# A change to a kernel

A Trainium2 kernel in Tile. Each change is traced through the code before it is run; then its result is given, and at the end why.

## The inputs

From the reference program:

~~~python
D_MODEL = 1024
BATCH = 1
SEQ = 2048
DEPTH = 1
DEC_BATCH = 1
DEC_SEQ = 64
PAST_LEN = 256
CHUNK = 64
Q_BLOCK = 128
MLA_HEADS = 8
MLA_NOPE = 64
MLA_ROPE = 32
MLA_QK = MLA_NOPE + MLA_ROPE
MLA_V = 64
MLA_Q_RANK = 384
MLA_KV_RANK = 256
ROPE_THETA = 10000.0
GLA_HEADS = 4
GLA_DK = 64
GLA_DV = 128
GLA_GATE_RANK = 16
GLA_TAU = 16.0
MIX_WIDTH = MLA_HEADS * MLA_V + GLA_HEADS * GLA_DV
FFN_DIM = 2816
CONV_W = 3
EPS = 1e-6
COL_SIZES = (MLA_Q_RANK, MLA_KV_RANK, MLA_ROPE, GLA_HEADS * GLA_DK, GLA_HEADS * GLA_DK,
             GLA_HEADS * GLA_DV, GLA_GATE_RANK, GLA_HEADS * GLA_DV)
IN_COLS = (MLA_Q_RANK + MLA_KV_RANK + MLA_ROPE + 2 * GLA_HEADS * GLA_DK
           + GLA_HEADS * GLA_DV + GLA_GATE_RANK + GLA_HEADS * GLA_DV)
kernel_name = 'hybrid_mla_gla_convffn_stream_step'
_drawn_inputs = setup_inputs
def setup_inputs(seed: int = 0) -> dict:
    key = jax.random.key(seed)
    ks = list(jax.random.split(key, 32))
    def nrm(i, shape, s=1.0):
        return jax.random.normal(ks[i], shape, jnp.float32) * s
    def gain(i, n):
        return 1.0 + nrm(i, (DEPTH, n), 0.02)
    return {
        'x_prompt': nrm(0, (BATCH, SEQ, D_MODEL)),
        'x_sample': nrm(1, (DEC_BATCH, DEC_SEQ, D_MODEL)),
        'c_prompt': nrm(2, (BATCH, D_MODEL)),
        'c_sample': nrm(3, (DEC_BATCH, D_MODEL)),
        'cache_ckv': nrm(4, (DEPTH, DEC_BATCH, PAST_LEN, MLA_KV_RANK)),
        'cache_kpe': nrm(5, (DEPTH, DEC_BATCH, PAST_LEN, MLA_ROPE)),
        'state_gla': nrm(6, (DEPTH, DEC_BATCH, GLA_HEADS, GLA_DK, GLA_DV)),
        'state_ffn_conv': nrm(7, (DEPTH, DEC_BATCH, CONV_W - 1, FFN_DIM)),
        'w_ada': nrm(8, (DEPTH, D_MODEL, 6 * D_MODEL), 0.5 * D_MODEL ** -0.5),
        'b_ada': nrm(9, (DEPTH, 6 * D_MODEL), 0.02),
        'g_norm1': gain(10, D_MODEL),
        'w_in': nrm(11, (DEPTH, D_MODEL, IN_COLS), D_MODEL ** -0.5),
        'g_qa': gain(12, MLA_Q_RANK),
        'w_uq': nrm(13, (DEPTH, MLA_Q_RANK, MLA_HEADS * MLA_QK), MLA_Q_RANK ** -0.5),
        'g_qn': gain(14, MLA_QK),
        'g_kva': gain(15, MLA_KV_RANK),
        'w_ukv': nrm(16, (DEPTH, MLA_KV_RANK, MLA_HEADS * (MLA_NOPE + MLA_V)), MLA_KV_RANK ** -0.5),
        'g_kn': gain(17, MLA_QK),
        'w_a2': nrm(18, (DEPTH, GLA_GATE_RANK, GLA_HEADS * GLA_DK), GLA_GATE_RANK ** -0.5),
        'b_a2': nrm(19, (DEPTH, GLA_HEADS * GLA_DK), 0.1),
        'g_gla': gain(20, GLA_DV),
        'w_out': nrm(21, (DEPTH, MIX_WIDTH, D_MODEL), MIX_WIDTH ** -0.5),
        'g_norm2': gain(22, D_MODEL),
        'w_up': nrm(23, (DEPTH, D_MODEL, 2 * FFN_DIM), D_MODEL ** -0.5),
        'w_conv': nrm(24, (DEPTH, CONV_W, FFN_DIM), CONV_W ** -0.5),
        'b_conv': nrm(25, (DEPTH, FFN_DIM), 0.02),
        'w_down': nrm(26, (DEPTH, FFN_DIM, D_MODEL), FFN_DIM ** -0.5),
    }
def setup_inputs(seed=0):
    import zlib
    import numpy as np
    out = dict(_drawn_inputs(seed))
    spreads = {}
    factors = {'cache_ckv': 3.493,
     'cache_kpe': 6.719,
     'g_qa': 8.0,
     'w_uq': 3.264,
     'g_qn': 8.0,
     'g_kva': 3.025,
     'g_kn': 8.0,
     'g_gla': 8.0,
     'g_norm2': 2.818,
     'b_conv': 8.0}
    for name, (base, spread) in spreads.items():
        noise = np.random.default_rng([zlib.crc32(name.encode()), seed]).standard_normal(out[name].shape)
        drawn = base * np.exp(spread * noise) if base else spread * noise
        out[name] = __import__('jax').numpy.asarray(drawn.astype(out[name].dtype))
    for name, factor in factors.items():
        out[name] = (out[name] * factor).astype(out[name].dtype)
    return out
~~~

## The kernel

This version passes the check below. Parts that the changes do not touch are left out, as marked.

~~~python
from contextlib import ExitStack
import numpy as np
import concourse.bacc as _bacc
import concourse.bass as bass
import concourse.tile as tile
from concourse import mybir
from concourse._compat import with_exitstack
from concourse.bass_utils import run_bass_kernel_spmd as _run
F32 = mybir.dt.float32
F32R = mybir.dt.float32r
BF16 = mybir.dt.bfloat16
U8 = mybir.dt.uint8
# ... lines 13 to 17 left out
P = 128
D = 1024
KD = D // P
SEQ = 2048
SMP = 64
PAST = 256
NT = SEQ // P
TOK = SEQ + SMP
KEYS = SEQ + PAST + SMP
# ... lines 27 to 29 left out
ROPE = 32
QK = NOPE + ROPE
QR = 384
KVR = 256
GH = 4
GDK = 64
GDV = 128
GR = 16
FF = 2816
NF = FF // P
EPS = 1e-6
SCALE = QK ** -0.5
C_KV = QR
C_GQ = QR + KVR + ROPE
C_GV = C_GQ + 512
C_LR = C_GV + 512
IN_COLS = C_LR + GR + 512
LEVELS = (64, 32, 16, 8, 4, 2, 1)
AHEAD = 2
# ... lines 49 to 55 stand in the diff
    tc: tile.TileContext,
    x_prompt, x_sample, c_prompt, c_sample, cache_ckv, cache_kpe, state_gla, state_ffn_conv,
    w_ada, b_ada, g_norm1, w_in, g_qa, w_uq, g_qn, g_kva, w_ukv, g_kn, w_a2, b_a2, g_gla,
    w_out, g_norm2, w_up, w_conv, b_conv, w_down,
    c_ident, c_fold, c_rope, c_sums, c_masks, c_hide,
    y_prompt, y_sample, ckv_prompt, kpe_prompt, gla_prompt, conv_prompt,
    ckv_sample, kpe_sample, gla_sample, conv_sample,
):
    nc = tc.nc
    V, S, G, T, Q = nc.vector, nc.scalar, nc.gpsimd, nc.tensor, nc.sync
    cst = ctx.enter_context(tc.tile_pool(name="cst", bufs=1))
    dr = ctx.enter_context(tc.tile_pool(name="dr", bufs=1, space=DRAM))
    ps = ctx.enter_context(tc.tile_pool(name="ps", bufs=8, space=PSUM))
    sm = ctx.enter_context(tc.tile_pool(name="sm", bufs=4))
    def bank():
        return ps.tile([P, 512], F32, tag="bank", name="bank")
    def const(shape, name, dt=F32):
        return cst.tile(shape, dt, tag=name, name=name)
    def split(hi, lo, src, hi_eng="act", lo_eng=None):
        if hi_eng == "act":
            S.copy(hi, src)
        else:
            V.tensor_copy(hi, src)
        (lo_eng or V).tensor_tensor(lo, src, hi.bitcast(F32), op=ALU.subtract)
    def mm3(out, lhs, rhs, first, last):
        pairs = ((lhs[0], rhs[0]), (lhs[0], rhs[1]), (lhs[1], rhs[0]))
        for i, (a, b) in enumerate(pairs):
            T.matmul(out, a, b, start=first and i == 0, stop=last and i == 2)
    def rsqrt(dst, src, scale, bias, n, w):
        m = sm.tile([P, w], F32, tag=f"ms{w}", name="ms")
        V.tensor_scalar(m[:n], src, scale, bias, op0=ALU.mult, op1=ALU.add)
        G.tensor_tensor(dst, m[:n], mhalf[:n, :w], op=ALU.pow)
    ident = const([P, P], "ident")
    Q.dma_start(ident, c_ident)
    mhalf = const([P, 8], "mhalf")
    G.memset(mhalf, -0.5)
    hT_d = [dr.tile([P, KD, P if t < NT else SMP], F32, tag=f"hTd{t}", name=f"hT_d{t}") for t in range(NT + 1)]
    qT_d = dr.tile([HM, QK, TOK], F32, tag="qTd", name="qT_d")
    kT_d = dr.tile([HM, QK, KEYS], F32, tag="kTd", name="kT_d")
    v_d = dr.tile([HM, P, NKT, 64], F32, tag="vd", name="v_d")
    mix_d = [dr.tile([512 if g < 4 else SMP, D], F32, tag=f"mixd{g}", name=f"mix_d{g}") for g in range(5)]
    x1_d = dr.tile([TOK, D], F32, tag="x1d", name="x1_d")
    comb_d = [dr.tile([P, 8, 4, 64], F32, tag=f"combd{t}", name=f"comb_d{t}") for t in range(4, NT)]
# ... lines 99 to 105 stand in the diff
        n, c0 = ((16, 0), (21, 16))[i]
        pt = bank()
        T.transpose(pt[:, :n], rows[i], ident[:n, :n])
        V.tensor_copy(cols[:, c0:c0 + n], pt[:, :n])
# ... lines 110 to 115 stand in the diff
    with tc.issue_after(silu.ins):
        S.preload_act_table_set("natural_log_exp_and_others")
    ones2 = const([P, 2, 2], "ones2", F32R)
    onesf = const([P, 2, 2], "onesf")
    V.memset(onesf, 0.0)
    for s in range(2):
        V.memset(onesf[:, s, s:s + 1], 1.0)
    V.tensor_copy(ones2, onesf)
    gqk_col = const([QK, 1], "gqk_col")
    fold = const([P, 64], "fold")
    def gains(pool):
        rows.append(pool.tile([21, P], F32, tag="rows1", name="rows1", bufs=1))
        V.memset(rows[1], 0.0)
        Q.dma_start(rows[1][0:8], as_rows(g_norm1))
        Q.dma_start(rows[1][8:16], as_rows(g_norm2))
        Q.dma_start(rows[1][16:19], as_rows(g_qa))
        Q.dma_start(rows[1][19:20, :NOPE], g_qn[:, :NOPE])
        Q.dma_start(rows[1][20:21, :NOPE], g_kn[:, :NOPE])
        Q.dma_start(fold, c_fold)
# ... lines 135 to 137 left out
        V.scalar_tensor_tensor(gqk_col[:NOPE], cols[:NOPE, 35:36], SCALE, cols[:NOPE, 36:37],
                               op0=ALU.mult, op1=ALU.mult)
        yield
    mod_a = [const([P, KD, 2], f"mod_a{i}") for i in range(2)]
    mod_b = [const([P, KD, 2], f"mod_b{i}") for i in range(2)]
    def ada_bias(pool, ci):
        bb = pool.tile([2, 512], F32, tag="ada_b", name="ada_b", bufs=2)
        Q.dma_start(bb, b_ada[:, ci * 512:(ci + 1) * 512].partition_broadcast(2))
# ... lines 146 to 150 left out
    def ada_rows(pool, ci, po, bb):
        mod, half = divmod(ci, 2)
        row = pool.tile([2, 512], F32, tag="ada_r", name="ada_r", bufs=2)
        V.tensor_tensor(row, po[:2, :], bb, op=ALU.add)
        if mod in (2, 5):
            Q.dma_start(gate_d[mod // 3, :, half * 512:(half + 1) * 512], row)
# ... lines 157 to 159 left out
        pc = bank()
        for j in range(4):
            T.transpose(pc[:, 2 * j:2 * j + 2], row[:, j * P:(j + 1) * P], ident[:2, :2])
        src = pc[:, :8].rearrange("p (j s) -> p j s", s=2)
        ks = slice(half * 4, half * 4 + 4)
        if is_scale:
            gcol = cols[:, 16 + 8 * i + half * 4:16 + 8 * i + half * 4 + 4]
            for s in range(2):
                V.scalar_tensor_tensor(mod_a[i][:, ks, s], src[:, :, s], 1.0, gcol, op0=ALU.add, op1=ALU.mult)
        else:
            V.tensor_copy(mod_b[i][:, ks, :], src)
    def ada_first(pool, mod):
        bbs = [ada_bias(pool, 2 * mod + i) for i in range(2)]
        ws = []
        for k in range(KD):
            w = stage(pool)
            Q.dma_start(w, w_ada[k * P:(k + 1) * P, mod * D:(mod + 1) * D])
            ws.append(w)
        yield
        po = [bank(), bank()]
        for k in range(KD):
            for i in range(2):
                T.matmul(po[i][:2, :], cs[:, k, :], ws[k][:, i * 512:(i + 1) * 512], start=k == 0, stop=k == KD - 1)
        yield
        gens_ = [ada_rows(pool, 2 * mod + i, po[i], bbs[i]) for i in range(2)]
# ... lines 185 to 187 left out
        run(*gens_)
    def stage(pool):
        return pool.tile([P, D], F32, tag="wst", name="wst", bufs=10)
    def ada_later(pool, cis):
        for ci in cis:
            bb = ada_bias(pool, ci)
            acc_ = [pool.tile([P, 512], F32, tag=f"ada_acc{s}", name=f"ada_acc{s}") for s in range(2)]
            for k in range(KD):
                w = ada_w(pool, ci, k, 4)
                for s in range(2):
                    if k == 0:
                        V.tensor_scalar(acc_[s], w, cs[:, k, s:s + 1], None, op0=ALU.mult)
                    else:
                        V.scalar_tensor_tensor(acc_[s], w, cs[:, k, s:s + 1], acc_[s], op0=ALU.mult, op1=ALU.add)
# ... lines 202 to 204 left out
            po = bank()
            for s in range(2):
                parts = [pool.tile([P, 512], F32R, tag="wst", name=f"ada_p{i}", bufs=4) for i in range(2)]
                split(*parts, acc_[s], lo_eng=G)
                for i in range(2):
                    T.matmul(po[:2, :], ones2[:, s, :], parts[i], start=s + i == 0, stop=s + i == 2)
            yield from ada_rows(pool, ci, po, bb)
            yield
    def run(*gens):
        for g in gens:
            for _ in g:
                pass
    def norm_rows(pool, x, n, bufs=1):
        junk = pool.tile([P, D], BF16, tag="junk", name="junk", bufs=1)
        ss = sm.tile([P, 1], F32, tag="ss", name="ss")
        S.activation(junk[:n], x[:n], AF.Square, accum_out=ss[:n])
        r = sm.tile([P, 1], F32, tag="r", name="r")
        rsqrt(r[:n], ss[:n], 1.0 / D, EPS, n, 1)
        xn = pool.tile([P, D], F32, tag="xn", name="xn", bufs=bufs)
        V.tensor_scalar(xn[:n], x[:n], r[:n], None, op0=ALU.mult)
        return xn
    def modulate_T(xn, n, i, seq, hT):
        for half in range(2):
            pt = bank()
            for j in range(4):
                k = half * 4 + j
                T.transpose(pt[:, j * n:(j + 1) * n], xn[:n, k * P:(k + 1) * P], ident[:n, :n])
            for j in range(4):
                k = half * 4 + j
                a, b = mod_a[i][:, k, seq:seq + 1], mod_b[i][:, k, seq:seq + 1]
                if j % 2:
                    S.activation(hT[:, k, :n], pt[:, j * n:(j + 1) * n], AF.Identity, scale=a, bias=b)
                else:
                    V.tensor_scalar(hT[:, k, :n], pt[:, j * n:(j + 1) * n], a, b, op0=ALU.mult, op1=ALU.add)
    c_g = ctx.enter_context(ExitStack())
    G_COLS = ((1024, 272), (0, 512), (512, 512), (1296, 256))
    w_g = {}
    def alloc_wg(pool, c, ks):
        w = G_COLS[c][1]
        for i in range(2):
            t_ = pool.tile([P, len(ks), w], F32R, tag=f"w_g{c}_{ks[0]}_{i}", name=f"w_g{c}_{ks[0]}_{i}")
            for j, k in enumerate(ks):
                w_g[c, k, i] = t_[:, j]
    def load_wg(pool, c, k, bufs):
        c0, w = G_COLS[c]
        s = pool.tile([P, 512], F32, tag="wst", name="wst", bufs=bufs)
        Q.dma_start(s[:, :w], w_in[k * P:(k + 1) * P, C_GQ + c0:C_GQ + c0 + w])
        split(w_g[c, k, 0], w_g[c, k, 1], s[:, :w])
    b_ = {}
    wh = None
    def gla_tile(t, n, seq, src, pos0, tok0):
        hT = wh.tile([P, KD, P], F32, tag="hT", name="hT")
        Q.dma_start(hT[:, :, :n], hT_d[t])
        hs = [wh.tile([P, KD, P], F32R, tag=f"hs{i}", name=f"hs{i}", bufs=2) for i in range(2)]
        split(hs[0][:, :, :n], hs[1][:, :, :n], hT[:, :, :n])
        yield "load"
        pr = {}
        def proj(c, k0, k1):
            c0, w = G_COLS[c]
            if k0 == 0:
                pr[c] = bank()
            for k in range(k0, k1):
                mm3(pr[c][:n, :w], [hs[i][:, k, :n] for i in range(2)],
                    [w_g[c, k, i] for i in range(2)], k == 0, k == KD - 1)
# ... lines 269 to 273 left out
        og = b_.get("wk", wh).tile([P, 512], F32, tag="og", name="og")
# ... lines 275 to 282 left out
        wk = b_["wk"]
        pt = bank()
# ... lines 285 to 315 left out
        pt = bank()
# ... lines 317 to 323 left out
        a_sb = b_["att"][2 if seq else t % 2]
# ... lines 325 to 355 left out
        gate = sg.rearrange("p (h e) -> p h e", e=GDV)
# ... lines 357 to 379 left out
        po = [bank(), bank()]
# ... lines 381 to 422 left out
        for dst, src, w in ((sums, c_sums, 3), (masks, c_masks, 4)):
# ... lines 424 to 429 left out
    with ExitStack() as c1:
        w1 = c1.enter_context(tc.tile_pool(name="w1", bufs=1))
        st = c1.enter_context(tc.tile_pool(name="st1", bufs=2))
        wk = c1.enter_context(tc.tile_pool(name="wk1", bufs=1))
        c_u = c1.enter_context(ExitStack())
        wu = c_u.enter_context(tc.tile_pool(name="wu", bufs=1))
# ... lines 436 to 450 left out
        def heads_T(src, n, dst_dram, tok0, scale):
            o = wk.tile([QK, HM, P], F32, tag="headT", name="headT", bufs=1)
            for half in range(2):
                pt = bank()
# ... lines 455 to 466 left out
        def keys(ckv, kpe, n, tab, kt):
# ... lines 468 to 475 left out
            pt = bank()
# ... lines 477 to 481 left out
            po = [bank(), bank()]
# ... lines 483 to 511 left out
        def mla_tile(t, n, seq, src, pos0, tok0):
# ... lines 513 to 552 left out
            pt = bank()
# ... lines 554 to 592 left out
        with tc.tile_pool(name="st0", bufs=2, side="right") as st0:
# ... lines 594 to 644 left out
        for t in range(len(tiles) + 2):
            at = lambda i: gens[i] if 0 <= i < len(tiles) else iter(())
# ... lines 647 to 679 left out
    def after_projections():
        nonlocal wr
        wr = c_r.enter_context(tc.tile_pool(name="wr", bufs=2, side="right"))
        for i in range(2):
            kk0.append(wr.tile([QK + 4, KEYS], F32R, tag=f"kk0_{i}", name=f"kk0_{i}", bufs=1))
            qq0.append(wr.tile([QK + 4, 512], F32R, tag=f"qq0_{i}", name=f"qq0_{i}", bufs=1))
        hide = []
        for i in range(2):
            hide.append(wr.tile([QK + 4, 512], F32, tag="qkst", name="hide", bufs=2))
# ... lines 689 to 707 left out
        for c0 in range(0, KEYS, 512):
# ... lines 709 to 727 left out
    def unit(h, kk, vv, tok0, nq, qn, key0, widths, masked):
# ... lines 729 to 734 left out
        def scores(i, c):
            w = widths[i]
            nt = -(-w // P)
# ... lines 738 to 743 left out
            po = bank()
            qs = [qq[j][:QK, i * qn:(i + 1) * qn] for j in range(2)]
            ks = [kk[j][:QK, key0 + a:key0 + b] for j in range(2)]
            rows = QK + 4 if masked and c == nch - 1 else QK
# ... lines 748 to 765 left out
        def turn(j):
# ... lines 767 to 769 left out
            pt = bank()
# ... lines 771 to 791 left out
        def close():
            oT = wk.tile([P, 512], F32, tag="oT", name="oT", bufs=1)
            S.copy(oT[:, :nq * qn], box["o"][:, :nq * qn])
            l = sm.tile([P, 4], F32, tag="l", name="l")
            V.tensor_reduce(l[:qn, :nq], ls[:qn, :nq, :nch], axis=AX.X, op=ALU.add)
            rl = sm.tile([P, 4], F32, tag="rl", name="rl")
            V.reciprocal(rl[:qn, :nq], l[:qn, :nq])
            box["c"] = oT, rl
        def finish():
# ... lines 801 to 804 left out
            ob = wk.tile([P, 4, 64], F32, tag="ob", name="ob")
# ... lines 806 to 849 left out
    def stream_values():
        late = []
# ... lines 852 to 874 left out
    with ExitStack() as c2:
# ... lines 876 to 884 left out
        wk = c2.enter_context(tc.tile_pool(name="wk2", bufs=1))
        for i in range(3):
            V.memset(att[i], 0.0)
        G.memset(ke, 0.0)
        G.memset(qe, 0.0)
# ... lines 890 to 894 left out
        b_.update(wk=wk, att=att, e=e, ke=ke, kl7=kl7, qe=qe, q0=q0, st=(st_p, st_s))
        gens = gla
        ada = ada_later(wk, range(4, 12))
        for t in range(len(tiles) + 1):
            g = gens[t] if t < len(tiles) else iter(())
            prev = gens[t - 1] if t else iter(())
            nxt = gens[t + 1] if t + 1 < len(tiles) else iter(())
# ... lines 902 to 906 left out
            if t == len(tiles):
                fill = lambda: step(tail.pop(0)) if tail else None
# ... lines 909 to 912 left out
            for _ in range(2):
# ... lines 914 to 920 left out
            for _ in range(4):
                if t != NT or _ < AHEAD // 2:
# ... lines 923 to 925 left out
                step(ada) if _ % 2 else None
# ... lines 927 to 929 left out
            if t == NT:
                for _ in range(AHEAD, KD, 2):
                    step(g)
                c_g.close()
                first_head = after_projections()
                tail = [first_head if c == "h" else s_steps for c in TAIL]
        run(first_head, ada)
# ... lines 937 to 939 left out
    c4 = ctx.enter_context(ExitStack())
    w3 = c4.enter_context(tc.tile_pool(name="w3", bufs=1))
    w_o = [[w3.tile([P, D], F32R, tag=f"w_o{i}_{k}", name=f"w_o{i}_{k}") for i in range(2)] for k in range(KD)]
    gt, wk4, h2 = {}, None, {}
    def out_tile(t, n, seq, src, pos0, tok0):
        mx = w3.tile([P, D], F32, tag="mx", name="mx", bufs=1)
        Q.dma_start(mx[:n], mix_d[tok0 // 512][tok0 % 512:tok0 % 512 + n])
        yield "load"
        wk = wk4
        if t in (0, 4, NT):
            gt[seq] = gate_rows(wk, 0, seq, "gate")
        x = wk.tile([P, D], F32, tag="x", name="x", bufs=1)
        Q.dma_start(x[:n], src)
        mT = [wk.tile([P, KD, P], F32R, tag=f"mT{i}", name=f"mT{i}", bufs=2) for i in range(2)]
        for half in range(2):
            pt = bank()
            for j in range(4):
                k = half * 4 + j
                T.transpose(pt[:, j * n:(j + 1) * n], mx[:n, k * P:(k + 1) * P], ident[:n, :n])
            hs_ = slice(half * 4, half * 4 + 4)
            split(mT[0][:, hs_, :n], mT[1][:, hs_, :n], pt[:, :4 * n].rearrange("p (j t) -> p j t", t=n))
        yield "mT"
        po = [bank(), bank()]
        for k in range(KD):
            for c in range(2):
                mm3(po[c][:n], [mT[i][:, k, :n] for i in range(2)],
                    [w_o[k][i][:, c * 512:(c + 1) * 512] for i in range(2)], k == 0, k == KD - 1)
        yield "proj"
        x1 = wk.tile([P, D], F32, tag="x1", name="x1", bufs=1)
        for c in range(2):
            cc = slice(c * 512, (c + 1) * 512)
            V.tensor_tensor(x1[:n, cc], po[c][:n], gt[seq][:n, cc], op=ALU.mult)
        V.tensor_tensor(x1[:n], x1[:n], x[:n], op=ALU.add)
        Q.dma_start(x1_d[tok0:tok0 + n], x1[:n])
# ... lines 974 to 977 left out
        for kh in range(2):
            pt = bank()
            for j in range(4):
                k = kh * 4 + j
                T.transpose(pt[:, j * n:(j + 1) * n], xn[:n, k * P:(k + 1) * P], ident[:n, :n])
            for j in range(4):
                k = kh * 4 + j
                a, b = mod_a[1][:, k, seq:seq + 1], mod_b[1][:, k, seq:seq + 1]
                dst = comb[:, kh:kh + 3:2, j, :hn]
                v = pt[:, j * n:(j + 1) * n].rearrange("p (y c) -> p y c", y=2)
                if j % 2:
                    S.activation(dst, v, AF.Identity, scale=a, bias=b)
                else:
                    V.tensor_scalar(dst, v, a, b, op0=ALU.mult, op1=ALU.add)
        c_ = lambda s: comb[:, s, :, :hn]
        G.tensor_tensor(c_(4), c_(2), c_(0), op=ALU.subtract)
        G.tensor_tensor(c_(5), c_(3), c_(4), op=ALU.subtract)
        G.tensor_tensor(c_(6), c_(3), c_(2), op=ALU.subtract)
        G.tensor_tensor(c_(7), c_(1), c_(5), op=ALU.subtract)
        if t < 4 or seq:
            c0 = 64 * (4 if seq else t)
            for m, s in PRODUCTS:
                split(h2[m][0][:, :, c0:c0 + hn], h2[m][1][:, :, c0:c0 + hn], c_(s), lo_eng=G if m > 4 else V)
        else:
            Q.dma_start(comb_d[t - 4], comb)
        yield "done"
    otiles = tiles[:4] + tiles[NT:] + tiles[4:NT]
    outs = [out_tile(*ti) for ti in otiles]
    with ExitStack() as c3:
        wk = c3.enter_context(tc.tile_pool(name="wk3", bufs=2))
        LEAD = 12.0
        c3.enter_context(tc.manual_schedule(engines={mybir.EngineType.PE,mybir.EngineType.Activation}))
        more = True
        while more:
            blocked = exps and alive[0] >= NPR
            if not blocked and (ta * 0.86 / 0.64 <= tb + LEAD or not ready and not open_[0]):
                d = next(s_steps, None)
                more = d is not None
                ta += d or 0.0
            else:
                tb += next(v_steps) or 0.0
        next(outs[0])
        for _ in range(2):
            while next(v_steps) is not None:
                pass
            for _ in range(8):
                next(v_steps)
    c_r.close()
    c5 = ctx.enter_context(ExitStack())
    hp = c5.enter_context(tc.tile_pool(name="hp", bufs=1, side="right"))
    def moving(m):
        h2[m] = [hp.tile([P, 4, HW], F32R, tag=f"h2_{m}_{i}", name=f"h2_{m}_{i}") for i in range(2)]
    for m, s in PRODUCTS:
        moving(m)
    def gate_rows(pool, g, s, tag):
        o = pool.tile([P, D], F32, tag=tag, name="gate", bufs=1)
        Q.dma_start(o, gate_d[g, s:s + 1].partition_broadcast(P))
        return o
# ... lines 1036 to 1075 stand in the diff
            pt = bank()
            T.transpose(pt[:, :n], src[:n], ident[:n, :n])
            V.tensor_copy(dst.rearrange("p j f -> p (j f)"), pt[:, :n])
        g2.append(gate_rows(fw, 1, 0, "gate"))
    with ExitStack() as c6:
        wk = wk4 = c6.enter_context(tc.tile_pool(name="wk4", bufs=2, side="right"))
        next(outs[0])
        for t in range(len(tiles) + 1):
            g = outs[t] if t < len(tiles) else iter(())
            prev = outs[t - 1] if t else iter(())
            nxt = outs[t + 1] if t + 1 < len(tiles) else iter(())
            next(nxt, None)
            next(g, None)
            if t == 0:
                next(g)
# ... lines 1091 to 1249 stand in the diff
    ident = np.eye(P, dtype=np.float32)
    fold = np.concatenate([np.eye(64, dtype=np.float32)] * 2, 0)
    inv = (np.float32(1.0) / (np.float32(10000.0) ** (np.arange(16, dtype=np.float32) / np.float32(16)))).astype(np.float32)
    ang = np.arange(SEQ, dtype=np.float32)[:, None] * inv[None, :]
    c, s = np.cos(ang), np.sin(ang)
    rope = np.concatenate([c, c, -s, s], 1).astype(np.float32)
    u = np.arange(P)[:, None]
    c = np.arange(P)[None, :]
    sums = np.zeros((P, 9, P), np.float32)
    masks = np.zeros((P, 8, P), np.float32)
    sums[:, 0] = u <= c
    sums[:, 8] = u > c
    for l, h in enumerate(LEVELS):
        blk, first = c // (2 * h), (c % (2 * h)) < h
        ref = blk * 2 * h + h - 1
        sums[:, 1 + l] = np.where(first, (u > c) & (u <= ref), (u > ref) & (u <= c))
        masks[:, l] = (u // (2 * h) == blk) & ((u % (2 * h)) < h) & ~first
    masks[:, 7] = u == c
    hide = np.zeros((2, 4, 512), np.float32)
# ... lines 1269 to 1271 left out
    return {"c_ident": ident, "c_fold": fold, "c_rope": rope, "c_sums": sums, "c_masks": masks, "c_hide": hide}
OUTS = {
    "y_prompt": (SEQ, D), "y_sample": (SMP, D), "ckv_prompt": (SEQ, KVR), "kpe_prompt": (SEQ, ROPE),
    "gla_prompt": (GH, GDK, GDV), "conv_prompt": (2, FF), "ckv_sample": (SMP, KVR), "kpe_sample": (SMP, ROPE),
    "gla_sample": (GH, GDK, GDV), "conv_sample": (2, FF),
}
def _build(arrays):
    nc = _bacc.Bacc("TRN2", target_bir_lowering=False, num_devices=1)
    aps = {n: nc.dram_tensor(n, a.shape, mybir.dt.from_np(a.dtype), kind="ExternalInput").ap()
# ... lines 1281 to 1287 left out
def _arrays(inputs):
    out = {}
    for n, a in inputs.items():
# ... lines 1291 to 1293 left out
        elif n in ("cache_ckv", "cache_kpe", "state_gla", "state_ffn_conv"):
# ... lines 1295 to 1299 left out
def kernel(**inputs):
# ... lines 1301 to 1303 left out
    lead = {"y_prompt": 1, "y_sample": 1}
    return tuple(np.asarray(res[n]).reshape((1,) * lead.get(n, 2) + OUTS[n]) for n in OUTS)
~~~

## The check

Each version is built for the chip and then run in the instruction-level simulator with its race detector on. The run must end, and the outputs must be finite and agree with the reference within bounds. A version can fail by a data race, a semaphore race, a deadlock, NaN or inf, wrong values, a read of memory that it has not written, or a refusal by the build. The simulator fills memory that was never written with NaN and refuses most reads of bytes that still belong to an earlier tile. Tile gives a tile its slot at its first write; tiles of one tag take their slots in the order in which the code first writes them, while other ready work may be reordered; a deadlock over slots is found when the kernel is built. The race detector takes semaphore waits and drains, with what follows from them, as order. Queue order serves between TensorE's matmuls and transposes, except in the row-tile case below; on another engine it does not order a compute instruction's write after an earlier compute instruction's read, whatever the distance. It also counts as data races, when nothing orders them, two engines on one PSUM bank and 32-partition quadrant, reads included; two matmuls from different row tiles of one tiling mode into one bank and quadrant; and two Pool instructions in which different Q7 cores both read or both write the same 16 partitions, the cores being counted from each operand's start partition. A wait on an engine's compute instruction covers its earlier compute instructions. Most reads of SBUF or PSUM bytes last written under another tensor's name are refused, padding included.

## Change 1, to the kernel above

~~~diff
--- before.py
+++ after.py
@@ -49,7 +49,7 @@
 TAIL = 'hhhsshss'
 PASSES = ((0, 4, True), (4, 6, False), (10, 6, False))
 HW = 384
-PRODUCTS = ((1, 0), (6, 5), (5, 4), (7, 6), (2, 1), (3, 3), (4, 7))
+PRODUCTS = ((1, 0), (6, 5), (2, 1), (5, 4), (3, 3), (7, 6), (4, 7))
 @with_exitstack
 def kernel_body(
     ctx: ExitStack,
@@ -99,7 +99,8 @@
     gate_d = dr.tile([2, 2, D], F32, tag="gated", name="gate_d")
     tiles = [(t, P, 0, x_prompt[t * P:(t + 1) * P], t * P, t * P) for t in range(NT)]
     tiles.append((NT, SMP, 1, x_sample, PAST, SEQ))
-    rows = [const([16, P], "rows0")]
+    c_0 = ExitStack()
+    rows = [c_0.enter_context(tc.tile_pool(name="r0", bufs=1)).tile([16, P], F32, tag="rows0", name="rows0")]
     as_rows = lambda a: a.rearrange("o (k p) -> (o k) p", p=P)
     cols = const([P, 37], "cols")
     def rows_to_cols(i):
@@ -110,6 +111,7 @@
     Q.dma_start(rows[0][0:8], as_rows(c_prompt))
     Q.dma_start(rows[0][8:16], as_rows(c_sample))
     rows_to_cols(0)
+    c_0.close()
     cs = const([P, KD, 2], "cs")
     for s in range(2):
         silu = S.activation(cs[:, :, s], cols[:, 8 * s:8 * s + 8], AF.Silu)
@@ -1036,40 +1038,35 @@
     c7 = ctx.enter_context(ExitStack())
     fw = fcol = hist = None
     g2 = []
-    def stationary(f):
-        raw = []
-        for c0 in (f * P, FF + f * P):
-            s = fw.tile([P, KD, P], F32, tag="fst", name="fst", bufs=3)
-            Q.dma_start(s, w_up[:, c0:c0 + P].rearrange("(k p) f -> p k f", p=P))
-            raw.append(s)
-        sd = fw.tile([P, D], F32, tag="fst", name="fst", bufs=3)
-        Q.dma_start(sd, w_down[f * P:(f + 1) * P])
-        a11, a12, a21, a22 = raw[0][:, :4], raw[0][:, 4:], raw[1][:, :4], raw[1][:, 4:]
-        s1, s2, s3, s4 = [fw.tile([P, 4, P], F32, tag="sraw", name="sraw", bufs=5) for _ in range(4)]
-        G.tensor_tensor(s1, a21, a22, op=ALU.add)
-        G.tensor_tensor(s2, s1, a11, op=ALU.subtract)
-        G.tensor_tensor(s3, a11, a21, op=ALU.subtract)
-        G.tensor_tensor(s4, a12, s2, op=ALU.subtract)
-        src = {1: a11, 2: a12, 3: s4, 4: a22, 5: s1, 6: s2, 7: s3}
-        wd = [fw.tile([P, D], F32R, tag=f"wd{i}", name=f"wd{i}", bufs=2) for i in range(2)]
-        out = {"d": wd}
-        yield out
-        for n, (m, s) in enumerate(PRODUCTS):
-            out[m] = [fw.tile([P, 4, P], F32R, tag=f"wu{m}_{i}", name=f"wu{m}_{i}") for i in range(2)]
-            split(*out[m], src[m], lo_eng=G if m in (3, 5, 6) else V)
-            if n == 3:
-                split(*wd, sd)
-            yield out
+    def load_rows(f):
+        s = fw.tile([P, D], F32, tag="fst", name="fst", bufs=4)
+        Q.dma_start(s, w_down[f * P:(f + 1) * P])
+        return s
+    def load_cols(c0):
+        s = fw.tile([P, KD, P], F32, tag="fst", name="fst", bufs=4)
+        Q.dma_start(s, w_up[:, c0:c0 + P].rearrange("(k p) f -> p k f", p=P))
+        return s
+    def two(tag, shape=(P, 4, P), bufs=1):
+        return [fw.tile(list(shape), F32R, tag=f"{tag}{i}", name=f"{tag}{i}", bufs=bufs) for i in range(2)]
+    def block_sum(raw, n):
+        a11, a12, a21, a22 = raw["a"][:, :4], raw["a"][:, 4:], raw["g"][:, :4], raw["g"][:, 4:]
+        raw[n] = s = fw.tile([P, 4, P], F32, tag="sraw", name="sraw", bufs=4)
+        x, y, op = {5: (a21, a22, ALU.add), 6: (raw.get(5), a11, ALU.subtract),
+                    7: (a11, a21, ALU.subtract), 3: (a12, raw.get(6), ALU.subtract)}[n]
+        G.tensor_tensor(s, x, y, op=op)
+    def block(raw, m):
+        return {1: lambda: raw["a"][:, :4], 2: lambda: raw["a"][:, 4:], 4: lambda: raw["g"][:, 4:]}.get(
+            m, lambda: raw[m])()
     def ffn_start():
         nonlocal fw, fcol, hist
         c4.close()
         fw = c7.enter_context(tc.tile_pool(name="fw", bufs=1))
         fcol = fw.tile([P, 4, NF], F32, tag="fcol", name="fcol")
         hist = fw.tile([P, 2, NF], F32, tag="hist", name="hist")
-        fr = fw.tile([4 * NF, P], F32, tag="sraw", name="fr", bufs=5)
+        fr = fw.tile([4 * NF, P], F32, tag="sraw", name="fr", bufs=4)
         Q.dma_start(fr[:3 * NF], w_conv.rearrange("j (f p) -> (j f) p", p=P))
         Q.dma_start(fr[3 * NF:], b_conv.rearrange("j (f p) -> (j f) p", p=P))
-        fh = fw.tile([4 * NF, P], F32, tag="sraw", name="fh", bufs=5)
+        fh = fw.tile([4 * NF, P], F32, tag="sraw", name="fh", bufs=4)
         Q.dma_start(fh[:2 * NF], state_ffn_conv.rearrange("j (f p) -> (j f) p", p=P))
         yield
         for src, dst, n in ((fr, fcol, 4 * NF), (fh, hist, 2 * NF)):
@@ -1091,159 +1088,245 @@
             if t == len(tiles) - 1:
                 start = ffn_start()
                 next(start)
-                weights = stationary(0)
-                w_f = next(weights)
+                raws = [{"a": load_cols(i * P), "g": load_cols(FF + i * P)} for i in range(2)]
+                for m in (5, 6, 7, 3):
+                    block_sum(raws[0], m)
             next(prev, None)
             next(nxt, None)
             if t == len(tiles):
-                run(start, weights)
+                run(start)
+                w_f = {}
+                for m, s in PRODUCTS:
+                    w_f[m] = two(f"wu{m}_")
+                    split(*w_f[m], block(raws[0], m), lo_eng=G if m in (3, 5, 6, 7) else V)
             next(prev, None)
     with ExitStack() as c8:
         wk = c8.enter_context(tc.tile_pool(name="wk5", bufs=1))
         halo = wk.tile([P, NF, 2], F32, tag="halo", name="halo")
         cout = [wk.tile([P, 2, NF], F32, tag=f"cout{s}", name=f"cout{s}") for s in range(2)]
-        def up(f, w, t0, nt, smp, behind):
-            np_ = nt * P
-            hp_ = nt * 64
-            cols_ = hp_ + (32 if smp else 0)
-            a_sb = wk.tile([P, 772], F32, tag="a_sb", name="a_sb")
-            if t0 == 0:
-                V.memset(a_sb[:, 0:2], 0.0)
-            else:
-                V.tensor_copy(a_sb[:, 0:2], halo[:, f, :])
+        acc = []
+        steps = [(p, f) for p in range(len(PASSES)) for f in range(NF)]
+        events = []
+        def at(t, fn, *args):
+            events.append((t, len(events), fn, args))
+        def parts(a, y, off, nt, smp):
+            np_, hp_ = nt * P, nt * 64
+            out = [(slice(0, hp_), a[:, off:off + np_].rearrange("p (t y c) -> p t y c", y=2, c=64)[:, :, y])]
             if smp:
-                V.tensor_copy(a_sb[:, np_ + 2:np_ + 4], hist[:, :, f])
-            def parts(a, y, off, gap):
-                out = [(slice(0, hp_), a[:, off:off + np_].rearrange("p (t y c) -> p t y c", y=2, c=64)[:, :, y])]
-                if smp:
-                    o = off + np_ + gap + 32 * y
-                    out.append((slice(hp_, hp_ + 32), a[:, o:o + 32].unsqueeze(1)))
-                return out
-            def cols3(a, s):
-                n = s.stop - s.start
-                return a[:, s].rearrange("p (t c) -> p t c", c=min(n, 64))
-            def product(m, b, first=True):
+                o = off + np_ + 2 + 32 * y
+                out.append((slice(hp_, hp_ + 32), a[:, o:o + 32].unsqueeze(1)))
+            return out
+        def cols3(a, s):
+            return a[:, s].rearrange("p (t c) -> p t c", c=min(s.stop - s.start, 64))
+        def slot(n, base, w, raw, raw_next, behind):
+            p, f = steps[n]
+            t0, nt, smp = PASSES[p]
+            cols_ = nt * 64 + (32 if smp else 0)
+            tot = nt * P + (SMP + 2 if smp else 0)
+            mm = 12 * (cols_ / 2.4 + 13) / 1000
+            o = {}
+            w_next = {}
+            seq = [1, 6, 2, 5, "d", 3, "d", 7, "d", 4] + ["d"] * 8
+            end, t = {}, base
+            def product(m, s, bank_of, first):
+                if first:
+                    o[bank_of] = bank()
+                b = o[bank_of]
                 for k in range(4):
                     for i, j in ((0, 0), (0, 1), (1, 0)):
                         T.matmul(b[:, :cols_], w[m][i][:, k], h2[m][j][:, k, :cols_],
                                  start=first and k + i + j == 0, stop=k == 3 and i == 1, skip_group_check=not first)
-                behind(m)
+            where = {1: ("b1", True), 6: ("b6", True), 2: ("b1", False), 5: ("b5", True), 3: ("b5", False),
+                     7: ("b7", True), 4: ("b7", False)}
+            for x in seq:
+                if x == "d":
+                    if behind:
+                        t = behind.pop(0)(t)
+                else:
+                    at(t, product, x, 0, *where[x])
+                    t = end[x] = t + mm
+            after = t
+            behind.clear()
             def keep(name, b):
-                o = wk.tile([P, HW], F32, tag=name, name=name)
-                S.copy(o[:, :cols_], b[:, :cols_])
-                return o
-            b1, b6 = bank(), bank()
-            product(1, b1)
-            m1 = keep("m1", b1)
-            product(6, b6)
-            u2 = m1
-            V.tensor_tensor(u2[:, :cols_], m1[:, :cols_], b6[:, :cols_], op=ALU.add)
-            b5 = bank()
-            product(5, b5)
-            m5 = keep("m5", b5)
-            b7 = bank()
-            product(7, b7)
-            m7 = keep("m7", b7)
-            G.tensor_tensor(m7[:, :cols_], m7[:, :cols_], u2[:, :cols_], op=ALU.add)
-            G.tensor_tensor(m5[:, :cols_], m5[:, :cols_], m7[:, :cols_], op=ALU.add)
-            c22 = m5
-            product(2, b1, False)
-            for s, v in parts(a_sb, 0, 2, 2):
-                S.copy(v, cols3(b1, s))
-            product(3, b5, False)
-            for s, v in parts(a_sb, 1, 2, 2):
-                V.tensor_tensor(v, cols3(u2, s), cols3(b5, s), op=ALU.add)
-            cv = wk.tile([P, 768], F32, tag="cv", name="cv")
-            segs = [(0, np_, 0)] + ([(np_, SMP, 2)] if smp else [])
+                o[name] = wk.tile([P, HW], F32, tag=name, name=name)
+                S.copy(o[name][:, :cols_], o[b][:, :cols_])
+            def add_bank(b):
+                V.tensor_tensor(o["m1"][:, :cols_], o["m1"][:, :cols_], o[b][:, :cols_], op=ALU.add)
+            def sum_kept(a, b):
+                G.tensor_tensor(o[a][:, :cols_], o[a][:, :cols_], o[b][:, :cols_], op=ALU.add)
+            def border():
+                a = o["a"] = wk.tile([P, 772], F32, tag="a_sb", name="a_sb")
+                if t0 == 0:
+                    V.memset(a[:, 0:2], 0.0)
+                else:
+                    V.tensor_copy(a[:, 0:2], halo[:, f, :])
+                if smp:
+                    V.tensor_copy(a[:, nt * P + 2:nt * P + 4], hist[:, :, f])
+            def first_half():
+                for s, v in parts(o["a"], 0, 2, nt, smp):
+                    S.copy(v, cols3(o["b1"], s))
+            def second_half():
+                for s, v in parts(o["a"], 1, 2, nt, smp):
+                    V.tensor_tensor(v, cols3(o["m1"], s), cols3(o["b5"], s), op=ALU.add)
+            def border_out():
+                e = nt * P
+                V.tensor_copy(halo[:, f, :] if t0 + nt < NT else cout[0][:, :, f], o["a"][:, e:e + 2])
+                if smp:
+                    V.tensor_copy(cout[1][:, :, f], o["a"][:, tot:tot + 2])
             col = lambda j: fcol[:, j, f:f + 1]
-            for s, n, o in segs:
-                v, a = cv[:, s:s + n], a_sb[:, s + o:s + o + n + 2]
-                V.tensor_scalar(v, a[:, :n], col(0), col(3), op0=ALU.mult, op1=ALU.add)
-                V.scalar_tensor_tensor(v, a[:, 1:n + 1], col(1), v, op0=ALU.mult, op1=ALU.add)
-                V.scalar_tensor_tensor(v, a[:, 2:n + 2], col(2), v, op0=ALU.mult, op1=ALU.add)
-            if t0 + nt < NT:
-                V.tensor_copy(halo[:, f, :], a_sb[:, np_:np_ + 2])
-            else:
-                V.tensor_copy(cout[0][:, :, f], a_sb[:, np_:np_ + 2])
-            if smp:
-                V.tensor_copy(cout[1][:, :, f], a_sb[:, np_ + SMP + 2:np_ + SMP + 4])
-            tot = np_ + (SMP if smp else 0)
-            S.activation(cv[:, :tot], cv[:, :tot], AF.Gelu_apprx_tanh)
-            for s, v in parts(cv, 1, 0, 0):
-                G.tensor_tensor(v, v, cols3(c22, s), op=ALU.mult)
-            product(4, b7, False)
-            V.tensor_tensor(u2[:, :cols_], u2[:, :cols_], b7[:, :cols_], op=ALU.add)
-            for s, v in parts(cv, 0, 0, 0):
-                V.tensor_tensor(v, v, cols3(u2, s), op=ALU.mult)
-            u = [wk.tile([P, 768], F32R, tag=f"u{i}", name=f"u{i}", bufs=2) for i in range(2)]
-            split(u[0][:, :tot], u[1][:, :tot], cv[:, :tot])
-            return u
-        def down(f, u, wd, t0, nt, smp):
-            if f == 0:
-                acc.clear()
-                acc.extend(wk.tile([P, D], F32, tag=f"acc{i}", name=f"acc{i}") for i in range(nt + smp))
-            for i in range(nt + smp):
-                n = P if i < nt else SMP
-                po = [bank(), bank()]
-                ts_ = slice(i * P, i * P + n)
-                for a, b in ((0, 0), (0, 1), (1, 0)):
+            def tap0():
+                o["cv"] = wk.tile([P, 768], F32, tag="cv", name="cv")
+                S.activation(o["cv"][:, :tot], o["a"][:, :tot], AF.Identity, scale=col(0), bias=col(3))
+            def tap(j):
+                v = o["cv"][:, :tot]
+                V.scalar_tensor_tensor(v, o["a"][:, j:j + tot], col(j), v, op0=ALU.mult, op1=ALU.add)
+            def gelu():
+                S.activation(o["cv"][:, :tot], o["cv"][:, :tot], AF.Gelu_apprx_tanh)
+            def gated(y, name, eng):
+                for s, v in parts(o["cv"], y, 0, nt, smp):
+                    eng.tensor_tensor(v, v, cols3(o[name], s), op=ALU.mult)
+            def u_hi():
+                o["u"] = [wk.tile([P, 768], F32R, tag=f"u{i}", name=f"u{i}", bufs=2) for i in range(2)]
+                S.copy(o["u"][0][:, :tot], o["cv"][:, :tot])
+            def lo(out, src, eng):
+                eng.tensor_tensor(out[1], src, out[0].bitcast(F32), op=ALU.subtract)
+            def u_lo():
+                u = o["u"]
+                V.tensor_tensor(u[1][:, :tot], o["cv"][:, :tot], u[0][:, :tot].bitcast(F32), op=ALU.subtract)
+            at(base + .5, border)
+            at(end[1] + .1, keep, "m1", "b1")
+            at(end[6] + .1, add_bank, "b6")
+            at(end[2] + .1, first_half)
+            at(end[5] + .1, keep, "m5", "b5")
+            at(end[3] + .1, second_half)
+            at(end[3] + .9, tap0)
+            at(end[3] + .95, border_out)
+            at(end[3] + 2.7, tap, 1)
+            at(end[3] + 3.7, tap, 2)
+            at(end[3] + 4.8, gelu)
+            at(end[7] + .1, keep, "m7", "b7")
+            at(end[7] + .6, sum_kept, "m7", "m1")
+            at(end[7] + 1.7, sum_kept, "m5", "m7")
+            at(max(end[7] + 2.8, end[3] + 5.7), gated, 1, "m5", G)
+            at(end[4] + .1, add_bank, "b7")
+            at(end[4] + .65, gated, 0, "m1", V)
+            at(end[4] + 1.3, u_hi)
+            at(after + 1.3, u_lo)
+            def rows():
+                o["sd"] = load_rows(f)
+            def rows_hi():
+                o["wd"] = two("wd", (P, D), 2)
+                S.copy(o["wd"][0], o["sd"])
+            at(base, rows)
+            at(end[6] + .8, rows_hi)
+            at(end[6] + 1.9, lambda: lo(o["wd"], o["sd"], V))
+            if raw is not None:
+                for i, m in enumerate((5, 6)):
+                    at(base + .5 + 1.3 * i, block_sum, raw, m)
+                for i, m in enumerate((7, 3)):
+                    at(end[6] + 2.1 + 1.3 * i, block_sum, raw, m)
+                def hi(m):
+                    w_next[m] = two(f"wu{m}_")
+                    S.copy(w_next[m][0], block(raw, m))
+                delay = {1: .6, 6: .2, 2: .6, 5: .6, 3: 1.8, 7: 2.1, 4: .2}
+                for m, _ in PRODUCTS:
+                    g = m in (3, 5, 6, 7)
+                    late = {7: max(end[7] + 3.7, end[3] + 6.6), 4: after + 2.5}.get(m, end[m] + delay[m] + .6)
+                    at(end[m] + delay[m], hi, m)
+                    at(late, lambda m=m, g=g: lo(w_next[m], block(raw, m), G if g else V))
+            if raw_next is not None:
+                g_ = (f + 2) % NF
+                def load_next(k):
+                    raw_next[k] = load_cols(g_ * P + (FF if k == "g" else 0))
+                at(end[2] + 2.5, load_next, "a")
+                at(after - 1, load_next, "g")
+            if f == NF - 1 and p + 1 < len(PASSES):
+                for m, s in PRODUCTS:
+                    pieces = []
+                    def fetch(i, s=s, pieces=pieces):
+                        x = fw.tile([P, 2, 4, 64], F32, tag="sraw", name="h2st", bufs=4)
+                        for j in range(2):
+                            Q.dma_start(x[:, j], comb_d[PASSES[p + 1][0] - 4 + i + j][:, s])
+                        pieces.append(x)
+                    view = lambda a, i: a[:, :, i * 64:i * 64 + P].rearrange("p k (t c) -> p k t c", c=64)
+                    def piece_hi(i, m=m, pieces=pieces):
+                        if i == 0:
+                            moving(m)
+                        S.copy(view(h2[m][0], i), pieces[i // 2].rearrange("p t k c -> p k t c"))
+                    def piece_lo(i, m=m, pieces=pieces):
+                        (G if i == 4 else V).tensor_tensor(
+                            view(h2[m][1], i), pieces[i // 2].rearrange("p t k c -> p k t c"),
+                            view(h2[m][0], i).bitcast(F32), op=ALU.subtract)
+                    for i in range(0, 6, 2):
+                        at(end[m] - 4 + i / 2, fetch, i)
+                        at(end[m] + 1.2 + i / 2, piece_hi, i)
+                        at(end[m] + 2 + i / 2, piece_lo, i)
+            def down_tile(i, t):
+                rows_ = P if i < nt else SMP
+                c0 = i * P if i < nt else nt * P + 2
+                def products():
+                    if f == 0 and i == 0:
+                        acc.clear()
+                        acc.extend(wk.tile([P, D], F32, tag=f"acc{j}", name=f"acc{j}") for j in range(nt + smp))
+                    o["po", i] = po = [bank(), bank()]
+                    for a, b in ((0, 0), (0, 1), (1, 0)):
+                        for c in range(2):
+                            T.matmul(po[c][:rows_], o["u"][a][:, c0:c0 + rows_],
+                                     o["wd"][b][:, c * 512:(c + 1) * 512], start=a + b == 0, stop=a == 1)
+                def add():
+                    o["acc", i] = acc[i]
                     for c in range(2):
-                        T.matmul(po[c][:n], u[a][:, ts_], wd[b][:, c * 512:(c + 1) * 512],
-                                 start=a + b == 0, stop=a == 1)
-                for c in range(2):
-                    cc = slice(c * 512, (c + 1) * 512)
-                    if f == 0:
-                        S.copy(acc[i][:n, cc], po[c][:n])
-                    else:
-                        V.tensor_tensor(acc[i][:n, cc], acc[i][:n, cc], po[c][:n], op=ALU.add)
+                        cc = slice(c * 512, (c + 1) * 512)
+                        x, y = acc[i][:rows_, cc], o["po", i][c][:rows_]
+                        if f == 0:
+                            S.copy(x, y)
+                        else:
+                            V.tensor_tensor(x, x, y, op=ALU.add)
+                at(t, products)
+                t += 6 * .232
+                at(t + .1, add)
                 if f == NF - 1:
-                    finish_tile(acc[i], n, t0 + i if i < nt else NT)
-                yield
-        def finish_tile(a, n, t):
-            gate = g2[0]
-            if t == NT:
-                gate = fw.tile([P, D], F32, tag="fst", name="gs", bufs=3)
-                Q.dma_start(gate[:n], gate_d[1, 1:2].partition_broadcast(n))
-            xs = fw.tile([P, D], F32, tag="fst", name="xs", bufs=3)
-            Q.dma_start(xs[:n], x1_d[t * P:t * P + n])
-            (V if t >= 10 and t < NT else G).tensor_tensor(a[:n], a[:n], gate[:n], op=ALU.mult)
-            V.tensor_tensor(a[:n], a[:n], xs[:n], op=ALU.add)
-            Q.dma_start(y_sample if t == NT else y_prompt[t * P:t * P + n], a[:n])
-        def reload(m, s, t0):
-            moving(m)
-            for i in range(0, 6, 2):
-                st_ = fw.tile([P, 2, 4, 64], F32, tag="sraw", name="h2st", bufs=5)
-                for j in range(2):
-                    Q.dma_start(st_[:, j], comb_d[t0 - 4 + i + j][:, s])
-                view = lambda a: a[:, :, i * 64:i * 64 + P].rearrange("p k (t c) -> p k t c", c=64)
-                split(view(h2[m][0]), view(h2[m][1]), st_.rearrange("p t k c -> p k t c"),
-                      lo_eng=G if i == 2 else V)
-        acc = []
-        pend = iter(())
-        steps = [(p, f) for p in range(len(PASSES)) for f in range(NF)]
-        for p, f in steps:
-            t0, nt, smp = PASSES[p]
-            nxt_w = stationary((f + 1) % NF) if (p, f) != steps[-1] else iter(())
-            w_next = next(nxt_w, None)
-            done = []
-            def behind(m):
-                next(nxt_w, None)
-                if f == NF - 1 and p + 1 < len(PASSES):
-                    reload(m, dict(PRODUCTS)[m], PASSES[p + 1][0])
-                done.append(m)
-                if len(done) > 1:
-                    next(pend, None)
-            u = up(f, w_f, t0, nt, smp, behind)
-            run(pend)
-            pend = down(f, u, w_f["d"], t0, nt, smp)
-            w_f = w_next
-        for s, dst in ((0, conv_prompt), (1, conv_sample)):
-            pt = bank()
-            T.transpose(pt[:2 * NF, :P], cout[s].rearrange("p j f -> p (j f)"), ident)
-            ob = wk.tile([P, 768], F32, tag="cv", name="ob")
-            V.tensor_copy(ob[:2 * NF, :P], pt[:2 * NF, :P])
-            Q.dma_start(dst.rearrange("j (f p) -> (j f) p", p=P), ob[:2 * NF, :P])
-        run(pend)
+                    tile_ = t0 + i if i < nt else NT
+                    def residual():
+                        o["gate"] = g2[0]
+                        if i == nt:
+                            o["gate"] = fw.tile([P, D], F32, tag="fst", name="gs", bufs=4)
+                            Q.dma_start(o["gate"][:rows_], gate_d[1, 1:2].partition_broadcast(rows_))
+                        o["xs", i] = fw.tile([P, D], F32, tag="fst", name="xs", bufs=4)
+                        Q.dma_start(o["xs", i][:rows_], x1_d[tile_ * P:tile_ * P + rows_])
+                    def gate_():
+                        a = o["acc", i][:rows_]
+                        (V if n + 1 == len(steps) or i % 2 else G).tensor_tensor(a, a, o["gate"][:rows_], op=ALU.mult)
+                    def finish_():
+                        a = o["acc", i][:rows_]
+                        V.tensor_tensor(a, a, o["xs", i][:rows_], op=ALU.add)
+                        Q.dma_start(y_sample if i == nt else y_prompt[tile_ * P:tile_ * P + rows_], a)
+                    at(t - 4, residual)
+                    at(t + 1.4, gate_)
+                    at(t + 2.5 if n + 1 == len(steps) or i % 2 else t + 4, finish_)
+                return t
+            return after, w_next, [lambda t, i=i: down_tile(i, t) for i in range(nt + smp)]
+        base, behind = 0.0, []
+        for n in range(len(steps)):
+            raw = raws[n + 1] if n + 1 < len(steps) else None
+            raws.append({})
+            base, w_f, behind = slot(n, base, w_f, raw, raws[n + 2] if n + 2 < len(steps) else None, behind)
+        def conv_state():
+            for s, dst in ((0, conv_prompt), (1, conv_sample)):
+                pt = bank()
+                T.transpose(pt[:2 * NF, :P], cout[s].rearrange("p j f -> p (j f)"), ident)
+                ob = wk.tile([P, 768], F32, tag="cv", name="ob")
+                V.tensor_copy(ob[:2 * NF, :P], pt[:2 * NF, :P])
+                Q.dma_start(dst.rearrange("j (f p) -> (j f) p", p=P), ob[:2 * NF, :P])
+        base += 1.0
+        for i, d in enumerate(behind):
+            if i == 2:
+                at(base + .01, conv_state)
+            base = d(base)
+        c8.enter_context(tc.manual_schedule(engines={
+            mybir.EngineType.PE, mybir.EngineType.Activation, mybir.EngineType.DVE, mybir.EngineType.Pool}))
+        for _, _, fn, args in sorted(events, key=lambda e: e[:2]):
+            fn(*args)
     c7.close()
     c5.close()
 def _constants():
~~~

### Trace

1. Hunks in order.
   - `PRODUCTS` is reordered to 1, 6, 2, 5, 3, 7, 4.
   - `rows0` moves from `cst` to a pool `r0`, closed after `rows_to_cols(0)`.
   - `stationary` becomes `load_rows`, `load_cols`, `two`, `block_sum`, `block`. Tag `fst` goes from 3 to 4 slots of 4096 bytes, `sraw` from 5 to 4 of 2048.
   - `ffn_start` now preloads `raws[0]` and `raws[1]` and forms four block sums.
   - `up`, `down`, `reload` become timed events, sorted and emitted under `manual_schedule` for PE, Activation, DVE and Pool. The sample gets a 2-column gap in `cv` and `u`.

2. `rows0`: it is read only by the transpose in `rows_to_cols(0)`, traced before `c_0.close()`. Its 512 bytes return to the allocator with that reader already recorded. Closed.

3. Space: `fst` adds 4096 bytes and `sraw` drops 2048, less 512 for `rows0`. The growth is small and the total cannot be formed from the printed lines.

4. Shapes in pass 0: `nt`=4, `smp` true, `tot` = 512+66 = 578. `a_sb` columns 0:2 come from the memset, 2:514 from the two halves, 514:516 from `hist`, 516:580 from the sample halves. `tap(2)` reads 2:580. All are written. `cv` 512:514 holds finite filler that no `down_tile` reads, since `c0` is 514 for the sample. `border_out` takes 512:514 and 578:580, the right pairs. Closed.

5. Startup of `sraw`: `fr`, `fh`, then sums 5, 6, 7, 3 into four slots. Sum 7 needs `fr` freed by a transpose traced later in `run(start)`. That stretch is outside this manual schedule, and the transpose needs only `fr`, `ident` and a bank, so other ready work can pass the waiting Pool add. No cycle shows.

6. Event order in slot 0. Is each `keep` traced before the second product into its bank? `cols_`=288 and `mm` = 12*(120+13)/1000 = 1.596. `behind` is `[]`, so each "d" leaves `t` unchanged. `end[5]`=6.384; product 3 is placed at 6.384, but `at(end[5] + .1, keep, "m5", "b5")` is at 6.484. Product 3 has `start` false and accumulates into `b5`, so `m5` copies P5+P3. Likewise product 4 is at `end[7]`, before `keep` of `m7`. In later slots a "d" of 6*.232 = 1.392 separates them. The dependency follows trace order, so f=0 of pass 0 gets a wrong `c22` on the second halves of its tiles. This is a wrong-values fault, if execution is reached.

7. `fst` in a transition slot (n=22, `cols_`=384, `mm`=2.076). Five `xs` tiles and one `gs` join the column loads. The tight point is `load_next("g")` at 20.49, behind `xs4` in tag order, whose consumer is a Pool `block_sum` at 21.99. `xs3` is freed by DVE at 22.6 and goes to `xs4`. `raws[23]["g"]` is freed by the DVE `lo` at 24, which does not depend on that Pool add. No cycle there.

8. `sraw` in slot 21 (p=0, f=21). The slot has five entries behind it. With base taken as 0: `end[1]`=1.596, `end[6]`=3.192, `end[2]`=4.788. The lines are `at(end[m] - 4 + i / 2, fetch, i)`, `piece_hi` at `end[m] + 1.2 + i / 2`, `piece_lo` at `end[m] + 2 + i / 2`, with i = 0, 2, 4. Each fetch takes a new `sraw` tile. `block_sum` for 5 and 6 also runs, at 0.5 and 1.8, since `raw` is `raws[22]`.

9. First writes of the tag, in sorted order:
   - m=1 i=0 at -2.40; m=1 i=2 at -1.40; m=6 i=0 at -0.81; m=1 i=4 at -0.40. These are four tiles. Slot 20's last `sraw` reader is the Pool `lo` of 7 at `end[7]`+3.7 = 16.06 of 18.13, so at -2.07. These four can take all four slots.
   - m=6 i=2 at 0.19 is the fifth tile.
   - sum 5 at 0.50 is the sixth.
   - m=2 i=0 at 0.79, m=6 i=4 at 1.19, m=2 i=2 at 1.79, then sum 6 at 1.80, the tenth.

   Sum 5 therefore needs two of the first four released, and sum 6 needs six releases.

10. Who releases them? A fetched piece is freed only after its ACT `piece_hi` and its `piece_lo`, which reads the `piece_hi` result. On ACT the order is: `keep` m1 at 1.70, `hi(1)` at 2.20, `piece_hi` of m=1 i=0 at 2.80, `hi(6)` at `end[6]`+.2 = 3.39, `piece_hi` of m=1 i=2 at 3.80, `piece_hi` of m=6 i=0 at 4.39, `piece_hi` of m=1 i=4 at 4.80. `hi(6)` is `S.copy(w_next[m][0], block(raw, m))` and reads sum 6.

11. Does a cycle close? Before `hi(6)`, ACT has handled one piece only, so one slot comes free, and it goes to the fifth tile. Sum 5 waits for a second release. Every other piece needs an ACT copy queued after `hi(6)`. `hi(6)` waits for sum 6, a Pool add placed after sum 5 that itself reads `raw.get(5)`. So ACT waits on Pool, Pool waits on an `sraw` slot, and that slot waits on ACT.

12. Can reordering break it? Activation and Pool are both in the `manual_schedule` engine set, so their order is the sorted order. Tiles of one tag are first written in code order, so sum 5 cannot pass the m=6 fetch, nor sum 6 the m=2 fetches. Could older tiles leave extra room? There are only four slots, all needed by the first four fetches. Sum 6 is five places past the first waiter, so one spare slot would not help. The question follows through to failure: the cycle holds for the printed times.

13. The second transition (n=43) has the same construction with `mm`=2.076, so it is exposed to the same pattern. It is not needed for the verdict.

14. Ranking. The slot cycle at n=21 does not depend on timing in the simulator, and a deadlock over slots is found at build. The wrong `c22` of step 6 is equally definite but needs a run. The forecast is that the build stops on the `sraw` deadlock, with wrong values behind it. The weakest premise is that the manual order is strict on ACT and Pool.

Verdict before the run: it deadlocks (chance of passing: 4 in 100).

### Result

The version deadlocked.

~~~text
DeadlockException: Deadlock detected!
Tile fst_19177 (needed by I-19178, InstDMACopy from kernel.py::1047) is waiting for a slot of tag 'fst' (without tag= or offset=, a tile's tag is its name) of pool 'fw' (bufs=4); all of that tag's slots are held by fst_18777, fst_19010, fst_19049, fst_19067.
Tile a_sb_19074 (needed by I-19075, InstMemset from kernel.py::1160) is waiting for a slot of tag 'a_sb' (without tag= or offset=, a tile's tag is its name) of pool 'wk5' (bufs=1); all of that tag's slots are held by a_sb_18923.
If the tiles on a line above must be live at the same time, raise bufs= for their tag or give some of them another tag.
  line 1385, in kernel: nc = _build(arrays)
  line 1367, in _build: with tile.TileContext(nc, schedule_with_timeline_sim=True) as tc:
~~~

## Trying a fix

The message names `a_sb_19074`, needed by the memset in `border`, and `fst_19177`, needed by the DMA in `load_cols`. In slot 0 `behind` is empty, so `end[3]` is 7.98 and `after` 11.172. Slot 1's `border` lands at 11.672, before slot 0's `tap` 2 at 11.68: both run on DVE, and the tap must release the one `a_sb`. The `fst` holder 18777 is likely `raws[1]["g"]`, whose last `lo` queues behind `border`. The line `base, behind = 0.0, []` sets it off. Five time-only entries supply the missing spacing and also cure step 6. Same slip elsewhere: step 11's `sraw` order, mended by later fetches with staggered pieces, and the tail, where `base += 1.0` traces the products before `u_lo` at `after + 1.3`.

~~~diff
--- before.py
+++ after.py
@@ -1259,7 +1259,9 @@
                             view(h2[m][0], i).bitcast(F32), op=ALU.subtract)
                     for i in range(0, 6, 2):
-                        at(end[m] - 4 + i / 2, fetch, i)
-                        at(end[m] + 1.2 + i / 2, piece_hi, i)
-                        at(end[m] + 2 + i / 2, piece_lo, i)
+                        z = {6: end[5] + .2, 2: end[5] + .25, 5: end[5] + 3.2,
+                             3: end[5] + 3.25}.get(m, end[m]) + i / 2
+                        at(z + 1.1, fetch, i)
+                        at(z + 1.2, piece_hi, i)
+                        at(z + 2, piece_lo, i)
             def down_tile(i, t):
                 rows_ = P if i < nt else SMP
@@ -1307,5 +1309,5 @@
                 return t
             return after, w_next, [lambda t, i=i: down_tile(i, t) for i in range(nt + smp)]
-        base, behind = 0.0, []
+        base, behind = 0.0, [lambda t: t + 6 * .232] * 5
         for n in range(len(steps)):
             raw = raws[n + 1] if n + 1 < len(steps) else None
@@ -1319,5 +1321,5 @@
                 V.tensor_copy(ob[:2 * NF, :P], pt[:2 * NF, :P])
                 Q.dma_start(dst.rearrange("j (f p) -> (j f) p", p=P), ob[:2 * NF, :P])
-        base += 1.0
+        base += 1.5
         for i, d in enumerate(behind):
             if i == 2:
~~~

Slot 0 now has `after` at 18.132, so `border` at 18.632 follows `tap` 2 at 13.072, and both `keep` copies precede the second products. In slots 21 and 43 at most four `sraw` tiles, sums and pieces together, are live in trace order. The tail products follow `u_lo` by 0.2. Slots 22 and 44 still let `fst` loads wait, but their releases come from DVE without needing the waiting Pool sum. The SBUF total and left-out lines remain the main risk. Chance of passing: 77 in 100.

The patched version deadlocked.

~~~text
DeadlockException: Deadlock detected!
Tile gs_23924 (needed by I-23925, InstDMACopy from kernel.py::1296) is waiting for a slot of tag 'fst' of pool 'fw' (bufs=4); all of that tag's slots are held by fst_23717, fst_23829, xs_23861, xs_23903.
If the tiles on a line above must be live at the same time, raise bufs= for their tag or give some of them another tag.
  line 1387, in kernel: nc = _build(arrays)
  line 1369, in _build: with tile.TileContext(nc, schedule_with_timeline_sim=True) as tc:
~~~

### A second try, on top of the first

The first try's faults are gone and one they hid shows: no `a_sb` or `sraw` tile waits now, and the build reaches slot 22. There `gs_23924` waits for `fst`, held by 23717, 23829, likely `raws[23]["g"]` and `raws[24]["a"]`, and by `xs_23861`, `xs_23903`, tiles 2 and 3. The sample's `residual`, traced at 17.492, overwrites `o["gate"]` before `gate_` of tile 2 at 18.032 and of tile 3 at 21.5. Both therefore read `gs`. The `finish_` of tiles 2 and 3 waits for them and alone releases those `xs` slots, so the cycle closes. The change's single key `o["gate"]` set it off, and the operand would be wrong too. A key per tile, as `"xs"`, `"acc"` and `"po"` have, supplies the right operand; more slots would leave the wrong operand.

~~~diff
--- before.py
+++ after.py
@@ -1291,13 +1291,14 @@
                     tile_ = t0 + i if i < nt else NT
                     def residual():
-                        o["gate"] = g2[0]
+                        o["gate", i] = g2[0]
                         if i == nt:
-                            o["gate"] = fw.tile([P, D], F32, tag="fst", name="gs", bufs=4)
-                            Q.dma_start(o["gate"][:rows_], gate_d[1, 1:2].partition_broadcast(rows_))
+                            o["gate", i] = fw.tile([P, D], F32, tag="fst", name="gs", bufs=4)
+                            Q.dma_start(o["gate", i][:rows_], gate_d[1, 1:2].partition_broadcast(rows_))
                         o["xs", i] = fw.tile([P, D], F32, tag="fst", name="xs", bufs=4)
                         Q.dma_start(o["xs", i][:rows_], x1_d[tile_ * P:tile_ * P + rows_])
                     def gate_():
                         a = o["acc", i][:rows_]
-                        (V if n + 1 == len(steps) or i % 2 else G).tensor_tensor(a, a, o["gate"][:rows_], op=ALU.mult)
+                        (V if n + 1 == len(steps) or i % 2 else G).tensor_tensor(
+                            a, a, o["gate", i][:rows_], op=ALU.mult)
                     def finish_():
                         a = o["acc", i][:rows_]
~~~

Tiles 2 and 3 now multiply by the prompt gate, so `finish_` at 20.632 and 22.6 frees their `xs` slots for `gs` and `xs` 4. The next `load_next("g")` can take the slot that DVE's `lo` frees at 23.992, without the Pool sum that waits for it. Slot 44 gets its slot likewise at 25.384. No tile is added. The SBUF total and races not yet reached remain as risks. Chance of passing: 80 in 100.

The patched version passed the check.

The run confirms that no deadlock over slots is left and that the values agree; the patched version was not run on a chip. The two patches together cure both reported faults. The first gives up the early piece fetches; no run tested that hunk, or the `base += 1.5` hunk, alone. The first try was wrong about the `fst` releases in slot 22: the `finish_` of tiles 2 and 3, which releases their `xs` slots, needed a `gate_` that read the waiting `gs`.

## Why change 1 failed

The rule is that a first write that waits for a slot must not stand, in a fixed engine order, ahead of an instruction that the slot's release needs; for the one-buffer `a_sb` that instruction is the old tile's last tap, on the same engine. It comes from Tile's slots and `manual_schedule`. Before the change, `up` traced its taps before the next `up` began. The second rule: a key rebound by an earlier event changes what later events read. `finish_tile` held `gate` as a local, one per tile.

On a chip. The build stops while the instructions are being ordered, so no program exists and nothing reaches a chip.

The trace in hindsight. Right outcome by a wrong cause: the trace blamed `sraw` at n=21, but the first build stopped at slot 1's `border`. Step 14 is false in "the build stops on the `sraw` deadlock": the message names `fst` and `a_sb`. Step 6 had slot 0's times, yet never compared `tap(2)` with the next `border`.

Step 7 is false in "No cycle there": it followed the `fst` slots but not the shared `o["gate"]`, and the second build stopped in that slot.

The `sraw` cycle of steps 8 to 11 recounts from the code, but no run showed it, since the first patch moved those fetches together with the other cure. Step 6's wrong `m5` and `m7` also recount and were not run by themselves. The first result bears on the strict manual order for DVE only. Step 3 left its space total unformed; the pass shows that the patched version fits. Step 1 is false in a detail without effect: the loads of `raws` and the four block sums stand in the tile loop after `next(start)`, not in `ffn_start`.

To carry over. When events sorted by computed times fix an engine's order, compare, for each tag, a first write that must wait for a buffer with the readers whose completion frees one, and follow what those readers wait for on other engines. Start with the one-buffer tags and with the first slot, where no `down_tile` adds time. Then check that no event rebinds a shared key before a later event that needs the old value reads it.
